# A change to a kernel

A Trainium2 kernel in raw Bass. Each change is traced through the code before it is run; then its result is given, and at the end why.

## The inputs

From the reference program:

~~~python
D_MODEL = 1024
BATCH = 1
SEQ = 1024
DEPTH = 1
MIX_WIDTH = D_MODEL
POOL_WINDOWS = (2, 4, 8, 16)
N_POOL_GROUPS = 4
POOL_WIDTH = D_MODEL // 4
POOL_GROUP = POOL_WIDTH // N_POOL_GROUPS
CONV_WIDTH = D_MODEL // 4
CONV_HEADS = 4
CONV_K = 3
HEAD_DIM = 64
N_Q_HEADS = (D_MODEL // 2) // HEAD_DIM
N_KV_HEADS = 2
GQA_GROUP = N_Q_HEADS // N_KV_HEADS
Q_WIDTH = N_Q_HEADS * HEAD_DIM
KV_WIDTH = N_KV_HEADS * HEAD_DIM
WINDOW = 128
BLOCK = 128
IN_SIZES = (POOL_WIDTH, CONV_WIDTH, CONV_WIDTH, CONV_WIDTH, Q_WIDTH, KV_WIDTH, KV_WIDTH)
IN_WIDTH = POOL_WIDTH + 3 * CONV_WIDTH + Q_WIDTH + 2 * KV_WIDTH
D_FF = 2816
EPS = 1e-6
NEG_INF = -1e30
kernel_name = "hybrid_pool_conv_swa_sink_block"
_drawn_inputs = setup_inputs
def setup_inputs(seed: int = 0) -> dict:
    key = jax.random.key(seed)
    ks = jax.random.split(key, 16)
    f32 = jnp.float32
    def nrm(k, shape, scale):
        return jax.random.normal(k, shape, f32) * scale
    def gain(k, width):
        return 1.0 + 0.1 * jax.random.normal(k, (DEPTH, width), f32)
    return {
        "x": nrm(ks[0], (BATCH, SEQ, D_MODEL), 1.0),
        "norm_mix_pre": gain(ks[1], D_MODEL),
        "w_in": nrm(ks[2], (DEPTH, D_MODEL, IN_WIDTH), D_MODEL ** -0.5),
        "pool_w": nrm(ks[3], (DEPTH, N_POOL_GROUPS, POOL_GROUP, POOL_GROUP), POOL_GROUP ** -0.5),
        "pool_scale": gain(ks[4], POOL_WIDTH),
        "conv_w": nrm(ks[5], (DEPTH, CONV_K, CONV_WIDTH), CONV_K ** -0.5),
        "attn_sinks": nrm(ks[6], (DEPTH, N_Q_HEADS), 0.5),
        "w_o": nrm(ks[7], (DEPTH, MIX_WIDTH, D_MODEL), MIX_WIDTH ** -0.5),
        "norm_mix_post": gain(ks[8], D_MODEL),
        "norm_ffn_pre": gain(ks[9], D_MODEL),
        "ffn_w_up": nrm(ks[10], (DEPTH, D_MODEL, 2 * D_FF), D_MODEL ** -0.5),
        "ffn_conv_w": nrm(ks[11], (DEPTH, CONV_K, 2 * D_FF), CONV_K ** -0.5),
        "ffn_conv_b": nrm(ks[12], (DEPTH, 2 * D_FF), 0.02),
        "ffn_w_down": nrm(ks[13], (DEPTH, D_FF, D_MODEL), D_FF ** -0.5),
        "norm_ffn_post": gain(ks[14], D_MODEL),
    }
def setup_inputs(seed=0):
    import zlib
    import numpy as np
    out = dict(_drawn_inputs(seed))
    spreads = {}
    factors = {'attn_sinks': 8.0, 'ffn_conv_b': 3.532}
    for name, (base, spread) in spreads.items():
        noise = np.random.default_rng([zlib.crc32(name.encode()), seed]).standard_normal(out[name].shape)
        drawn = base * np.exp(spread * noise) if base else spread * noise
        out[name] = __import__('jax').numpy.asarray(drawn.astype(out[name].dtype))
    for name, factor in factors.items():
        out[name] = (out[name] * factor).astype(out[name].dtype)
    return out
~~~

## The kernel

This version passes the check below. Parts that the changes do not touch are left out, as marked.

~~~python
from contextlib import ExitStack
import concourse.bass as bass
import numpy as np
from concourse import mybir
F32 = mybir.dt.float32
F32R = mybir.dt.float32r
U32 = mybir.dt.uint32
ALU = mybir.AluOpType
ACT = mybir.ActivationFunctionType
AX = mybir.AxisListType
P = 128
SEQ = 1024
DM = 1024
KD = DM // P
NT = SEQ // P
HALF = 512
IN_W = 1792
NIN = IN_W // P
DFF = 2816
NF = DFF // P
# ... lines 21 to 27 left out
RAW = 4
SPLIT = 2
W_O0 = NIN
UP0 = W_O0 + KD
# ... lines 32 to 39 left out
PLAIN = 1
SEVEN = NF - PLAIN
# ... lines 42 to 46 left out
DOWN_RING = 6
LEAD = 2
TAIL = 4
RING = 6
ENTRY_LAST = (4, 5, 6, 7)
def build(nc, consts, x, norm_mix_pre, w_in, pool_w, pool_scale, conv_w, attn_sinks, w_o,
# ... lines 53 to 65 left out
    w_up_v = ffn_w_up[0].rearrange("(k p) c -> p k c", p=P)
    NC = consts.shape[1]
    ctx = ExitStack()
    with ctx:
        def alloc(stack, name, shape, dt=F32):
            return stack.enter_context(nc.sbuf_tensor(name, shape, dt))
        def sem(name):
            return ctx.enter_context(nc.semaphore(name))
# ... lines 74 to 137 left out
        xb2.close()
        xc = ExitStack()
        gain_b = alloc(xc, "gain_b", [P, DM])
        mhi_even = alloc(xc, "mhi_even", [P, KD, P], F32R)
        xres = alloc(xc, "xres", [P, DM])
        mlo_even = alloc(xc, "mlo_even", [P, KD, P], F32R)
        x2b = alloc(xc, "x2b", [P, 2, DM])
        mhi_odd = alloc(xc, "mhi_odd", [P, KD, P], F32R)
        mlo_odd = alloc(xc, "mlo_odd", [P, KD, P], F32R)
        hrow_c = alloc(xc, "hrow_c", [P, DM])
        mhi, mlo = (mhi_even, mhi_odd), (mlo_even, mlo_odd)
        xc.close()
        x1.close()
        x2_ = ExitStack()
        r_hi = [alloc(x2_, f"r_hi{i}", [P, 4, 4, P], F32R) for i in range(4)]
        r_lo = [alloc(x2_, f"r_lo{i}", [P, 4, 4, P], F32R) for i in range(4)]
        w2hi = alloc(x2_, "w2hi", [P, 2, DM], F32R)
        w2lo = alloc(x2_, "w2lo", [P, 2, DM], F32R)
        w_sums = alloc(x2_, "w_sums", [P, 4, HALF])
# ... lines 157 to 162 stand in the diff
        x2a.close()
        x3_ = ExitStack()
        dhi = alloc(x3_, "dhi", [P, 2, DM], F32R)
        dlo = alloc(x3_, "dlo", [P, 2, DM], F32R)
        x3_.close()
        r_raw = {0: wraw[:, 0:2, :].rearrange("p s (h c) -> p (s h) c", h=2),
                 2: wraw[:, 2:4, :].rearrange("p s (h c) -> p (s h) c", h=2),
                 1: r_full[1][:, :, :], 3: r_full[3][:, :, :]}
        act_sum = cst[:, 0:HALF]
        v_chan = pool_d[:, 1, :]
        ps = ctx.enter_context(nc.psum_tensor("ps", [P, 8, HALF], F32))
        def banks(b, n=2):
            return ps[:, b:b + n, :].rearrange("p b c -> p (b c)")
# ... lines 176 to 181 left out
        def pool_sc(i):
            return par_a[:, 4 * NF + i:4 * NF + i + 1]
        def conv_tap(j, c):
            at = 4 * NF + 2 + 2 * j + c
            return par_a[:, at:at + 1]
        def ffn_tap(j, f):
            return par_b[:, bass.ds(f, 1)] if j == 2 else par_a[:, bass.ds(2 * NF * j + f, 1)]
        def ffn_bias(f):
            return par_b[:, bass.ds(2 * NF + f, 1)]
# ... lines 191 to 198 left out
        landed = [sem(f"w_landed{i}") for i in range(RAW)]
# ... lines 200 to 204 left out
        w_copied = sem("down_weight_blocks_copied")
        w_summed = sem("down_weight_blocks_added")
# ... lines 207 to 212 stand in the diff
        par_turned = sem("params_transposed")
        par_ok = sem("params_ready")
# ... lines 215 to 217 left out
        rstd_ready = sem("rstd_ready")
        hrow_ready = sem("hrow_ready")
        turned = sem("hrow_transposed")
        ht_rounded = sem("ht_rounded")
        ht_split = sem("ht_split")
# ... lines 223 to 250 left out
        wo_done = sem("wo_done")
        wo_norm = sem("wo_normed")
        x2_ready = sem("x2_ready")
        up_done = sem("up_done")
        neg_ready = sem("neg_bias_ready")
        quartered = sem("h2_quarters_added")
        r_taken = sem("h2_differences_taken_from_psum")
        r_made = sem("h2_differences_made")
        r_rounded = sem("h2_differences_rounded")
        r_split = sem("h2_differences_split")
        summed = sem("weight_sums_made")
        u_rounded = sem("weight_entries_rounded")
        u_split = sem("weight_entries_split")
        seven_done = sem("seven_products_done")
# ... lines 265 to 297 left out
        def buffer_saved(engine, p):
            engine.wait_ge(act_saved[p % 2], saved(p))
            if p >= HK:
                engine.wait_ge(act_added[p % 2], added(p))
        def sum_saved_of(engine, p):
            if p < HK:
                engine.wait_ge(sum_saved, 48 * (p + 1))
            else:
                engine.wait_ge(sum_added, 16 * (p + 1 - HK))
        def step_place(s, lo):
            at = s % DOWN_RING
            return (((w2lo if lo else w2hi), (wlo if lo else whi), (dlo if lo else dhi))[at // 2])[:, at % 2, :]
        def step_raw(s):
# ... lines 311 to 316 stand in the diff
            return hi[:, tiles, ks, :]
        def entry(q, i, lo):
            at = (4 * q + i) % RING
            if at < 2:
                return (w2lo if lo else w2hi)[:, at, :].rearrange("p (h c) -> p h c", h=2)
            if at < 4:
                return (wlo if lo else whi)[:, at - 2, :].rearrange("p (h c) -> p h c", h=2)
# ... lines 324 to 329 stand in the diff
            b = 4 * (pair % 2)
            return b, b + 1, b + 2, b + 3
        @block.sync
        def _(sp):
            def buffer_free(n):
                if not isinstance(n, int) or n >= RAW:
                    sp.wait_ge(w_split, n - RAW + 1)
            def load_in(n):
                c = IN_ORDER[n]
                buffer_free(n)
                sp.dma_start(wraw[:, n % RAW, :].rearrange("p (k c) -> p k c", k=KD),
                             w_in_v[:, :, c * P:(c + 1) * P]).then_inc(landed[n % RAW], 16)
            def load_wo(k):
                n = W_O0 + k
                buffer_free(n)
                sp.dma_start(wraw[:, n % RAW, :], w_o[0, k * P:(k + 1) * P, :])\
                  .then_inc(landed[n % RAW], 16)
            def load_up(n, slot, pair, val):
                buffer_free(n)
                sp.dma_start(wraw[:, slot, :].rearrange("p (k c) -> p k c", k=KD),
                             w_up_v[:, :, bass.ds(pair * P + val * DFF, P)])\
                  .then_inc(landed[slot], 16)
            def load_step(s):
                i, k = divmod(s, HK)
                if s < RAW:
                    sp.wait_ge(u_split, 4 * (SEVEN - 2 + s // 2) + 4)
                else:
                    sp.wait_ge(d_split, s - RAW + 1)
# ... lines 358 to 360 left out
                if s == HK:
                    for p in (NF - 2, NF - 1):
                        sp.wait_ge(act_saved[p % 2], saved(p))
                if s == 2 * HK:
                    for p in (NF - 2, NF - 1):
# ... lines 366 to 378 left out
                raw = step_raw(s)
                sp.dma_start(wraw[:, raw, 0:HALF], act_src).then_inc(down_landed[raw], 16)
                sp.dma_start(wraw[:, raw, HALF:], w_src).then_inc(down_landed[raw], 16)
# ... lines 382 to 391 stand in the diff
                                 w_up_v[:, :, p * P + val * DFF:(p + 1) * P + val * DFF])\
                      .then_inc(landed[up_slot(n)], 16)
# ... lines 394 to 404 left out
            def load_x(t):
                if t >= 3:
                    sp.wait_ge(hrow_ready, t - 2)
# ... lines 408 to 411 left out
            sp.dma_start(gain_a[:, :], norm_mix_pre.broadcast_to([P, DM])).then_inc(gain_in, 16)
# ... lines 413 to 421 left out
            sp.dma_start(par_rows[0:4 * NF, 0, :], taps[0:4 * NF, :]).then_inc(params_in, 16)
# ... lines 423 to 426 left out
            sp.dma_start(par_rows[0:2 * NF, 1, :], taps[4 * NF:6 * NF, :])\
              .then_inc(params_in, 16)
            sp.dma_start(par_rows[2 * NF:4 * NF, 1, :],
                         ffn_conv_b[0].rearrange("(f p) -> f p", p=P)).then_inc(params_in, 16)
            sp.dma_start(sinks[:, :], attn_sinks.broadcast_to([P, NH])).then_inc(params_in, 16)
            for n in range(RAW, 6):
                load_in(n)
            sp.wait_ge(hrow_ready, NT)
            sp.dma_start(gain_a[:, :], norm_mix_post.broadcast_to([P, DM]))\
# ... lines 436 to 438 left out
            for k in range(KD):
# ... lines 440 to 443 left out
            sp.dma_start(gain_b[:, :], norm_ffn_pre.broadcast_to([P, DM]))\
              .then_inc(gains_mix_in, 16)
            sp.dma_start(xres[:, :], x_d[0:P, :]).then_inc(xres_in, 16)
# ... lines 447 to 452 stand in the diff
                if t < NT - 1:
                    sp.dma_start(xres[:, :], x_d[(t + 1) * P:(t + 2) * P, :])\
                      .then_inc(xres_in, 16)
# ... lines 456 to 462 stand in the diff
            for s in range(RAW):
                load_step(s)
            save_act(NF - 3)
            save_act(NF - 2)
            for s in range(RAW, 2 * RAW):
                load_step(s)
            save_act(NF - 1)
            for s in range(2 * RAW, STEPS):
# ... lines 471 to 491 left out
        def _(pool):
# ... lines 493 to 509 left out
            pool.wait_ge(ht_split, NT)
# ... lines 511 to 524 left out
            def whole_quarter(i, out):
                hi, lo = (block_of(h, i).rearrange("p t k c -> p t (k c)") for h in (h2hi, h2lo))
                pool.tensor_tensor(r_full[out][:, :, :], hi, lo, ALU.add).then_inc(quartered, 1)
            def sum_weights(q):
                pair = PLAIN + q
# ... lines 530 to 536 stand in the diff
                                   raw[:, 2:3, :].broadcast_to([P, 2, HALF]), ALU.add)\
                    .then_inc(summed, 1)
                pool.wait_ge(summed, 3 * q + 1)
                pool.tensor_tensor(w_sums[:, 2, :], w_sums[:, 1, :], raw[:, 0, :], ALU.add)\
                    .then_inc(summed, 1)
                pool.wait_ge(summed, 3 * q + 2)
                pool.tensor_tensor(w_sums[:, 3, :], w_sums[:, 2, :], raw[:, 1, :], ALU.add)\
                    .then_inc(summed, 1)
# ... lines 545 to 553 stand in the diff
                pool.wait_ge(act_ready, p + 1)
                pool.wait_ge(act_saved[k % 2], saved(k))
# ... lines 556 to 558 left out
                        .then_inc(act_added[j], 16)
                pool.wait_ge(sum_ready, p + 1)
# ... lines 561 to 566 stand in the diff
                                   max_dma_last_dim=4 * HALF).then_inc(w_summed, 16)
                if PLAIN + q - 2 >= HK:
                    add_act(PLAIN + q - 2)
            add_act(NF - 2)
            add_act(NF - 1)
            for t in range(4):
                root(3 * NT + t, 3 * NT + 1 + t)
            for t in range(4):
# ... lines 575 to 580 left out
                pool.tensor_scalar(meansq[:, i:i + 1], sumsq[:, i:i + 1], 1.0 / DM, EPS,
# ... lines 582 to 586 left out
        def _(act):
            def round_weight(base, q, hi, slot):
                n = base + RAW * q
                act.wait_ge(landed[base % RAW], 16 * (base // RAW + 1 + q))
# ... lines 591 to 603 left out
            def round_h(i, hi):
                act.wait_ge(turned, i + 1)
                if NT <= i < NT + 4:
                    act.wait_ge(w_split, W_O0 + KD)
                    act.activation(r_raw[0][:, i - NT, :], ps[:, turn_banks(i)[0], :], ACT.Copy)
                elif i >= NT + 4:
                    act.wait_ge(w_split, UP0 + 2)
                    act.activation(r_raw[2][:, i - NT - 4, :], ps[:, turn_banks(i)[0], :], ACT.Copy)
                act.activation(hi[:, i % NT, :, :].rearrange("p k c -> p (k c)"),
                               banks(*turn_banks(i)), ACT.Copy).then_inc(ht_rounded, 1)
# ... lines 614 to 631 left out
            src = take(0)
# ... lines 633 to 637 left out
            act.activation(v_chan, take(1), ACT.Copy).then_inc(v_ready, 1)
            round_ring(3)
            def round_q(j):
                src = take(use_of[2 + j])
# ... lines 642 to 664 left out
            def copy_attended(u):
                act.wait_ge(pv_done, u + 1)
                b, kv = UNIT[u]
                act.activation(mix_att[:, b, kv, 0:2, :].rearrange("p k c -> p (k c)"),
                               ps[:, 7, 0:2 * P], ACT.Copy).then_inc(pv_out, 1)
            def copy_pooled(i):
                act.wait_ge(pool_mixed, i + 1)
                act.activation(mix_pc[:, :, i, :], banks(4).rearrange("p (t c) -> p t c", t=NT),
                               ACT.Copy, scale=pool_sc(i)).then_inc(pool_out, 1)
            def evacuate(s):
                if s < 0:
                    round_q(3)
                elif s < 2:
# ... lines 678 to 681 left out
                    act.activation(pool_u[:, PAD:], take(7 + s), ACT.Copy).then_inc(pool_in, 1)
                elif s % 3 == 2:
# ... lines 684 to 687 left out
                    act.activation(gate_y[:, :], take(7 + s), ACT.Copy).then_inc(gate_in, 1)
            def start_conv(c):
                act.wait_ge(conv_v, c + 1)
                act.activation(gate_y[:, :], conv_in[:, :], ACT.Copy,
                               scale=conv_tap(2, c)).then_inc(conv_y, 1)
            act.wait_ge(par_ok, 3)
            for u in range(UNITS):
# ... lines 695 to 707 left out
                    copy_pooled(POOL_SLOT.index(u))
                if u == 8:
# ... lines 710 to 715 stand in the diff
                act.activation(mhi[t % 2][:, 0:4, :], mix_pc[:, t, :, :], ACT.Copy)
                act.activation(mhi[t % 2][:, 4:8, :].rearrange("p (v k) c -> p v (k c)", v=2),
                               mix_att[:, t, :, 0:2, :].rearrange("p v k c -> p v (k c)"),
                               ACT.Copy).then_inc(mix_rounded, 1)
# ... lines 720 to 734 left out
            for k in range(4, KD):
                round_wo(k)
            act.wait_ge(mix_conv, 3)
            for t in range(NT):
                src = wo_bank(t)
                act.wait_ge(wo_done, t + 1)
                if t >= 2:
                    act.wait_ge(x2_saved[t % 2], 16 * (t // 2))
                act.activation(x2b[:, t % 2, :], banks(src), ACT.Square,
# ... lines 744 to 749 left out
                act.activation(hrow_c[:, :], x2b[:, t % 2, :], ACT.Square,
                               accum_out=sumsq[:, NT + 2 * t + 1:NT + 2 * t + 2])\
# ... lines 752 to 757 stand in the diff
                if val == 0:
                    act.activation(yg[:, p % 2, :], banks(4 * (p % 2)), ACT.Identity,
                                   bias=ffn_bias(p), scale=ffn_tap(2, p)).then_inc(yg_started, 1)
                else:
                    act.activation(yv[:, p % 2, :], banks(4 * (p % 2) + 2), ACT.Identity,
                                   bias=ffn_bias(p + NF), scale=ffn_tap(2, p + NF))\
                       .then_inc(yv_started, 1)
            def start_silu(p):
                act.wait_ge(up_freed, 2 * p + 1)
# ... lines 767 to 796 stand in the diff
                act.wait_ge(seven_done, 7 * q + which + 1)
                if which == 0 and pair >= 2:
# ... lines 799 to 803 left out
                act.activation(out, ps[:, (v0, g1, v0)[which], :], ACT.Copy).then_inc(kept, 1)
            def start_gate(q):
                pair = PLAIN + q
                act.wait_ge(seven_done, 7 * q + 6)
# ... lines 808 to 810 left out
            def start_value(q):
                pair = PLAIN + q
                act.wait_ge(seven_done, 7 * q + 7)
                act.wait_ge(folded, 3 * q + 3)
                act.activation(yv[:, pair % 2, :], banks(4 * (pair % 2) + 2), ACT.Identity,
                               bias=neg_bias[:, pair:pair + 1], scale=ffn_tap(2, pair + NF))\
                   .then_inc(yv_started, 1)
            def round_step(s):
                i = s // HK
                before = s - DOWN_RING
                if s < 2:
                    act.wait_ge(seven_done, 7 * (SEVEN - 2) + 6 + s)
                elif s < 4:
                    act.wait_ge(seven_done, 7 * (SEVEN - 1) + 2 + s)
                elif s < DOWN_RING:
                    act.wait_ge(seven_done, 7 * SEVEN)
                elif before % HK >= HK - LEAD:
                    act.wait_ge(bank_done, 4 * (before // HK + 1))
                else:
                    act.wait_ge(step_done, (HK - LEAD) * (before // HK) + before % HK + 1)
                act.wait_ge(down_landed[step_raw(s)], 32 * (s // RAW + 1))
                hi, raw = step_place(s, False), wraw[:, step_raw(s), :]
                if i == NEGATED:
                    act.activation(hi[:, 0:HALF], raw[:, 0:HALF], ACT.Copy, scale=-1.0)
                    act.activation(hi[:, HALF:], raw[:, HALF:], ACT.Copy).then_inc(d_rounded, 1)
                else:
                    act.activation(hi, raw, ACT.Copy).then_inc(d_rounded, 1)
            def copy_product(i, t):
                out = {0: ffb[:, t, 0:HALF], 1: ffa[:, t, 0:HALF], 3: ffa[:, t, HALF:]}[i]
                act.wait_ge(bank_done, 4 * i + t + 1)
                act.activation(out, ps[:, t, :], ACT.Copy).then_inc(part_copied, 1)
            def square(src, total, seen):
                if seen > 0:
                    act.wait_ge(squared, 3 * NT + seen)
# ... lines 845 to 875 stand in the diff
                        round_step(s)
                start_gate(q)
            start_value(SEVEN - 1)
            start_silu(NF - 1)
# ... lines 880 to 895 left out
        def _(dve):
# ... lines 897 to 901 left out
            def low_weight(base, q, hi, lo, slot):
                n = base + RAW * q
                dve.wait_ge(w_rounded, n + 1)
                dve.tensor_tensor(lo[:, slot, :], wraw[:, base % RAW, :], hi[:, slot, :],
                                  ALU.subtract).then_inc(w_split, 1)
            def low_ring(n):
                r = n if n < W_O0 else n - KD
                low_weight(n, 0, whi, wlo, r % SPLIT)
            def norm_x(t):
# ... lines 911 to 913 left out
                dve.scalar_tensor_tensor(hrow_a[:, t % 2, :], xin[:, t % 3, :], rstd[:, t:t + 1],
                                         gain_a[:, :], ALU.mult, ALU.mult)\
                   .then_inc(hrow_ready, 1)
            def low_h(i, hi, lo):
                dve.wait_ge(ht_rounded, i + 1)
                flat = "p k c -> p (k c)"
                dve.tensor_tensor(lo[:, i % NT, :, :].rearrange(flat), banks(*turn_banks(i)),
                                  hi[:, i % NT, :, :].rearrange(flat), ALU.subtract)\
                   .then_inc(ht_split, 1)
# ... lines 923 to 929 stand in the diff
            norm_x(1)
            low_ring(0)
# ... lines 932 to 946 left out
            src = take(0)
# ... lines 948 to 958 left out
            dve.tensor_copy(par_a[:, :], ps[:, 6, 0:4 * NF + 8]).then_inc(par_ok, 1)
            dve.tensor_copy(par_b[:, :], ps[:, 7, 0:4 * NF]).then_inc(par_ok, 1)
# ... lines 961 to 965 left out
            def low_q(j):
                src = take(use_of[2 + j])
# ... lines 968 to 1034 left out
            def pool_means(i):
# ... lines 1036 to 1044 left out
                dve.tensor_tensor(pool_d[:, i, 0:PAD], pool_d[:, i, 0:PAD],
                                  pool_u[:, PAD:2 * PAD], ALU.subtract).then_inc(pool_ready, 1)
# ... lines 1047 to 1066 left out
            def mixer_work(u):
# ... lines 1068 to 1075 left out
                elif s == 0:
                    pool_means(0)
                elif s == 1:
                    longer_sums()
                elif s % 3 == 0 and s > 0:
                    conv_taps((s - 2) // 3)
            for u in range(UNITS):
# ... lines 1083 to 1092 left out
                if 4 <= u < 9:
                    norm_probs(u)
# ... lines 1095 to 1100 stand in the diff
                dve.wait_ge(mix_rounded, t + 1)
                dve.tensor_tensor(mlo[t % 2][:, 0:4, :], mix_pc[:, t, :, :],
                                  mhi[t % 2][:, 0:4, :], ALU.subtract)
                parts = [m[t % 2][:, 4:8, :].rearrange("p (v k) c -> p v (k c)", v=2)
                         for m in (mlo, mhi)]
                dve.tensor_tensor(parts[0], mix_att[:, t, :, 0:2, :]
                                  .rearrange("p v k c -> p v (k c)"), parts[1], ALU.subtract)\
# ... lines 1108 to 1118 left out
            for k in range(1, KD):
                low_wo(k)
            dve.wait_ge(gains_mix_in, 32)
            for t in range(NT):
# ... lines 1123 to 1136 left out
                dve.wait_ge(rstd_ready, i + 2)
                dve.scalar_tensor_tensor(hrow_c[:, :], rows, rstd[:, i + 1:i + 2], gain_b[:, :],
# ... lines 1139 to 1144 stand in the diff
                                                   y[:, 1:], ALU.mult, ALU.add))
                dve.scalar_tensor_tensor(y[:, 2:], src[:, :SEQ - 2], ffn_tap(0, f), y[:, 2:],
                                         ALU.mult, ALU.add).then_inc(up_freed, 1)
            def low_step(s):
                dve.wait_ge(d_rounded, s + 1)
                hi, lo, raw = step_place(s, False), step_place(s, True), wraw[:, step_raw(s), :]
                if s // HK == NEGATED:
                    dve.scalar_tensor_tensor(lo[:, 0:HALF], raw[:, 0:HALF], -1.0, hi[:, 0:HALF],
                                             ALU.mult, ALU.subtract)
                    dve.tensor_tensor(lo[:, HALF:], raw[:, HALF:], hi[:, HALF:], ALU.subtract)\
                       .then_inc(d_split, 1)
                else:
                    dve.tensor_tensor(lo, raw, hi, ALU.subtract).then_inc(d_split, 1)
# ... lines 1158 to 1160 left out
            def value_taps(p):
                dve.wait_ge(yv_started, p + 1)
                add_taps(yv[:, p % 2, :], banks(4 * (p % 2) + 2), p + NF)
            def gate_value(p, sign):
# ... lines 1165 to 1177 left out
                if p >= 1:
                    sum_saved_of(dve, p - 1)
# ... lines 1180 to 1202 stand in the diff
                dve.wait_ge(seven_done, 7 * q + 4 + which)
                dve.wait_ge(kept, 3 * q + 1 + which)
# ... lines 1205 to 1225 stand in the diff
                if q >= 1:
# ... lines 1227 to 1236 stand in the diff
                    fold(q, 0)
                    low_entry(q + 1, 2)
                    fold(q, 1)
                    low_entry(q + 1, 3)
                else:
                    fold(q, 0)
                    low_step(0)
                    low_step(1)
# ... lines 1245 to 1251 stand in the diff
            def add_product(i, t):
                left, right = ffb[:, t, 0:HALF], ffb[:, t, HALF:]
# ... lines 1254 to 1257 left out
                elif i == 4:
                    dve.wait_ge(part_added, 4 + 2 * t)
                    dve.scalar_tensor_tensor(right, ps[:, t, :], -1.0, right, ALU.mult, ALU.subtract)\
# ... lines 1261 to 1263 left out
                    dve.scalar_tensor_tensor(ps[:, 4 + t, :], right, -1.0, ffa[:, t, HALF:],
                                             ALU.mult, ALU.subtract).then_inc(part_added, 1)
# ... lines 1266 to 1299 left out
        def _(pe):
# ... lines 1301 to 1305 left out
            def turn(i, rows):
                pe.wait_ge(hrow_ready, i + 1)
# ... lines 1308 to 1312 left out
            def turn_x(t):
                if t >= 2:
                    pe.wait_ge(ht_split, t - 1)
# ... lines 1316 to 1338 left out
            for pair in range(NT // 2):
                tiles = slice(2 * pair, 2 * pair + 2)
                pe.wait_ge(ht_split, 2 * pair + 2)
# ... lines 1342 to 1353 left out
            pe.transpose(ps[:, 7, 0:4 * NF], par_rows[0:4 * NF, 1, :],
                         ident[0:4 * NF, 0:4 * NF]).then_inc(par_turned, 1)
# ... lines 1356 to 1456 left out
            def first_two_tiles():
# ... lines 1458 to 1467 left out
                for t in range(2):
                    for k in range(KD // 2, KD):
# ... lines 1470 to 1472 left out
                    last.then_inc(wo_done, 1)
            def out_project(t, ks):
# ... lines 1475 to 1478 left out
                if ks[-1] == KD - 1:
                    last.then_inc(wo_done, 1)
            def turn_x2(t):
                if t == 0:
                    pe.wait_ge(conv_v, 2)
                elif t == 1:
                    pe.wait_ge(pv_out, UNITS)
# ... lines 1486 to 1492 stand in the diff
            turn_x2(0)
            out_project(2, range(4, KD))
            turn_x2(1)
            for t in range(3, NT):
                out_project(t, range(KD))
                turn_x2(t - 1)
            def up(i, c, ks=range(KD)):
                return channels(2 * (i % 4) + c, i % 2, h2hi, h2lo, half_of(c), ks)
            pe.wait_ge(wo_norm, NT - 1)
            pe.wait_ge(ht_split, NT + 4)
            pe.wait_ge(w_split, UP0 + 1)
# ... lines 1504 to 1510 stand in the diff
            pe.wait_ge(ht_split, 2 * NT)
            up(0, 1).then_inc(up_done, 1)
            up(1, 1).then_inc(up_done, 1)
            def seventh(q, s, i, half, hi, lo, bank, fresh):
                pe.wait_ge(u_split, 4 * q + i + 1)
                w_hi, w_lo = entry(q, i, False), entry(q, i, True)
                acc = ps[:, bank, :].rearrange("p (t c) -> p t c", t=4)
                for k in range(4):
                    w = slice(k * P, (k + 1) * P)
                    last = product(acc, w_hi[:, half, w], w_lo[:, half, w], hi[:, :, k, :],
                                   lo[:, :, k, :], fresh and k == 0, k == 3, True)
                last.then_inc(seven_done, 1)
            for q in range(SEVEN):
# ... lines 1524 to 1535 stand in the diff
                pe.wait_ge(kept, 3 * q + 1)
                seventh(q, 3, 2, 0, r_hi[1], r_lo[1], v0, False)
                seventh(q, 4, 0, 1, block_of(h2hi, 1), block_of(h2lo, 1), g0, True)
                pe.wait_ge(kept, 3 * q + 3)
                seventh(q, 5, 1, 0, r_hi[2], r_lo[2], v0, False)
                seventh(q, 6, 2, 1, block_of(h2hi, 2), block_of(h2lo, 2), g1, False)
                if q == 0:
                    pe.wait_ge(r_split, 4)
                pe.wait_ge(folded, 3 * q + 2)
                seventh(q, 7, 3, 0, r_hi[3], r_lo[3], v0, False)
            def down_free(i, t):
                if i in (0, 2) and t == 0:
                    pe.wait_ge(up_freed, 2 * NF - (i == 0) * 2)
                elif i in (1, 3, 4):
                    pe.wait_ge(part_copied, {1: 0, 3: 4, 4: 8}[i] + t + 1)
                elif i == 5:
                    pe.wait_ge(part_added, 4 + 2 * t + 1)
                elif i == 6:
                    pe.wait_ge(part_added, 4 + 2 * t + 2)
            for i, (_, bank, fresh) in enumerate(DOWN_PRODUCTS):
# ... lines 1556 to 1558 left out
                for ks in groups:
                    for t in range(4):
# ... lines 1561 to 1563 left out
                        for k in ks:
# ... lines 1565 to 1567 left out
                            hi, lo = step_place(s, False), step_place(s, True)
# ... lines 1569 to 1600 left out
~~~

## The check

Each version is built for the chip and then run in the instruction-level simulator with its race detector on. The run must end, and the outputs must be finite and agree with the reference within bounds. A version can fail by a data race, a semaphore race, a deadlock, NaN or inf, wrong values, a read of memory that it has not written, or a refusal by the build. The simulator fills memory that was never written with NaN and refuses most reads of bytes that still belong to an earlier tile.

## Change 1, to the kernel above

~~~diff
--- before.py
+++ after.py
@@ -157,6 +157,10 @@
         yg = alloc(x2_, "yg", [P, 2, SEQ])
         yv = alloc(x2_, "yv", [P, 2, SEQ])
         x2_.close()
+        x2w = ExitStack()
+        alloc(x2w, "under_w_second", [P, 3 * 4 * HALF])
+        w_second = alloc(x2w, "w_second", [P, 2, DM])
+        x2w.close()
         x2a = ExitStack()
         alloc(x2a, "under_r_made", [P, 4 * 4 * HALF])
         r_full = [alloc(x2a, f"r_full{i}", [P, 4, HALF]) for i in range(4)]
@@ -207,6 +211,7 @@
         down_landed = [sem(f"down_landed{i}") for i in range(RAW)]
         x2_in = [sem(f"x2_in{i}") for i in range(4)]
         out_saved = [sem(f"out_saved{i}") for i in range(4)]
+        second_in = sem("second_pair_landed")
         w_rounded = sem("w_rounded")
         w_split = sem("w_split")
         set_ = sem("small_consts_set")
@@ -311,6 +316,12 @@
             return (DOWN0 + s + 2) % RAW
         def up_slot(n):
             return n % RAW if n < UP0 + 2 else (n + 2) % RAW
+        def up_landed(engine, n):
+            pair = (n - UP0) // 2
+            if pair == 1:
+                engine.wait_ge(second_in, 32)
+            else:
+                engine.wait_ge(landed[up_slot(n)], 16 * (n // RAW + 1 - (pair % 2)))
         def block_of(hi, i):
             tiles, ks = ((slice(0, 4), slice(0, 4)), (slice(0, 4), slice(4, 8)),
                          (slice(4, 8), slice(4, 8)))[i]
@@ -324,6 +335,8 @@
             t = 4 + 2 * (at - 4)
             return (h2lo if lo else h2hi)[:, t:t + 2, 0:4, :].rearrange("p t k c -> p t (k c)")
         def raw_blocks(pair):
+            if pair == 1:
+                return w_second[:, :, :].rearrange("p s (h c) -> p (s h) c", h=2)
             s = up_slot(UP0 + 2 * pair)
             return wraw[:, s:s + 2, :].rearrange("p s (h c) -> p (s h) c", h=2)
         def pair_banks(pair):
@@ -382,10 +395,11 @@
             def load_pair(p):
                 for val in range(2):
                     n = UP0 + 2 * p + val
-                    if p <= 2:
-                        sp.wait_ge(r_split, p)
-                        if p == 2:
-                            sp.wait_ge(r_made, 1)
+                    if p == 2:
+                        sp.wait_ge(r_split, 1)
+                        sp.wait_ge(r_made, 1)
+                    elif p == 3:
+                        sp.wait_ge(r_split, 2)
                     else:
                         sp.wait_ge(u_split, 4 * (p - 2 - PLAIN) + 4)
                     sp.dma_start(wraw[:, up_slot(n), :].rearrange("p (k c) -> p k c", k=KD),
@@ -447,6 +461,12 @@
             for n in range(UP0, UP0 + 2):
                 load_up(n, n % RAW, (n - UP0) // 2, (n - UP0) % 2)
             for t in range(NT):
+                if t == NT - 1:
+                    sp.wait_ge(wo_done, NT)
+                    for val in range(2):
+                        sp.dma_start(w_second[:, val, :].rearrange("p (k c) -> p k c", k=KD),
+                                     w_up_v[:, :, P + val * DFF:2 * P + val * DFF])\
+                          .then_inc(second_in, 16)
                 sp.wait_ge(x2_ready, t + 1)
                 sp.dma_start(x2_dram[t * P:(t + 1) * P, :], x2b[:, t % 2, :])\
                   .then_inc(x2_saved[t % 2], 16)
@@ -456,7 +476,7 @@
             sp.wait_ge(hrow_ready, 2 * NT)
             sp.dma_start(gain_a[:, :], norm_ffn_post.broadcast_to([P, DM]))\
               .then_inc(gain_out_in, 16)
-            for p in range(1, NF):
+            for p in range(2, NF):
                 load_pair(p)
                 if p >= 3:
                     save_act(p - 3)
@@ -530,7 +550,7 @@
                 raw = raw_blocks(pair)
                 for val in range(2):
                     n = UP0 + 2 * pair + val
-                    pool.wait_ge(landed[up_slot(n)], 16 * (n // RAW + 1))
+                    up_landed(pool, n)
                 if q >= 1:
                     pool.wait_ge(u_split, 4 * q - 1)
                 pool.tensor_tensor(w_sums[:, 0:2, :], raw[:, 0:4:3, :],
@@ -545,9 +565,6 @@
             pool.wait_ge(wo_done, NT)
             for q in x2_saved:
                 pool.wait_ge(q, 16 * NT // 2)
-            whole_quarter(1, 3)
-            pool.wait_ge(ht_split, 2 * NT)
-            whole_quarter(2, 1)
             def add_act(p):
                 k, j = p - HK, p % 2
                 rows = slice(k * P, (k + 1) * P)
@@ -561,6 +578,10 @@
                 pool.dma_start(r_dram[4][rows, :], act_sum, accum_op=ALU.add).then_inc(sum_added, 16)
             for q in range(SEVEN):
                 sum_weights(q)
+                if q == 0:
+                    pool.wait_ge(ht_split, 2 * NT)
+                    whole_quarter(2, 1)
+                    whole_quarter(1, 3)
                 if q == 5:
                     pool.wait_ge(w_summed, 48)
                     pool.dma_start(s_dram[4][:, :], s_dram[2][:, :], accum_op=ALU.add,
@@ -710,6 +731,24 @@
                     evacuate(2)
             def round_wo(k):
                 round_weight(W_O0 + k, 0, wo_hi, k)
+            def round_entry(q, i):
+                pair = PLAIN + q
+                before = 4 * q + i - RING
+                if before >= 0:
+                    act.wait_ge(seven_done, 7 * (before // 4) + ENTRY_LAST[before % 4])
+                elif (4 * q + i) % RING >= 2:
+                    act.wait_ge(up_done, 2 * PLAIN)
+                if i in (0, 3):
+                    n = UP0 + 2 * pair + (i == 3)
+                    up_landed(act, n)
+                    raw = raw_blocks(pair)
+                    src = raw[:, 0:2, :] if i == 0 else raw[:, 3:4, :]
+                else:
+                    act.wait_ge(summed, 3 * q + (1 if i == 1 else 3))
+                    src = w_sums[:, 0:2, :] if i == 1 else w_sums[:, 2:4, :]
+                out = entry(q, i, False)
+                act.activation(out[:, 0:1, :] if i == 3 else out, src, ACT.Copy)\
+                   .then_inc(u_rounded, 1)
             def round_mix(t):
                 if t >= 2:
                     act.wait_ge(wo_done, t - 1)
@@ -752,6 +791,8 @@
                    .then_inc(squared, 1)
                 if t in (3, 4):
                     round_ring(UP0 + t - 3)
+            act.wait_ge(hrow_ready, 2 * NT)
+            round_entry(0, 0)
             round_h(2 * NT - 1, h2hi)
             def start_plain(p, val):
                 act.wait_ge(up_done, 2 * p + val + 1)
@@ -767,30 +808,12 @@
                 act.activation(yg[:, p % 2, :], yg[:, p % 2, :], ACT.Silu).then_inc(silu_done, 1)
             def round_difference(i):
                 if i in (0, 2):
-                    act.wait_ge(r_taken, 4)
+                    act.wait_ge(r_taken, 8)
                 else:
                     act.wait_ge(r_made, 1 + i // 2)
                 act.activation(r_hi[i][:, :, :, :].rearrange("p t k c -> p (t k c)"),
                                r_raw[i].rearrange("p t c -> p (t c)"),
                                ACT.Copy).then_inc(r_rounded, 1)
-            def round_entry(q, i):
-                pair = PLAIN + q
-                before = 4 * q + i - RING
-                if before >= 0:
-                    act.wait_ge(seven_done, 7 * (before // 4) + ENTRY_LAST[before % 4])
-                elif (4 * q + i) % RING >= 2:
-                    act.wait_ge(up_done, 2 * PLAIN)
-                if i in (0, 3):
-                    n = UP0 + 2 * pair + (i == 3)
-                    act.wait_ge(landed[up_slot(n)], 16 * (n // RAW + 1))
-                    raw = raw_blocks(pair)
-                    src = raw[:, 0:2, :] if i == 0 else raw[:, 3:4, :]
-                else:
-                    act.wait_ge(summed, 3 * q + (1 if i == 1 else 3))
-                    src = w_sums[:, 0:2, :] if i == 1 else w_sums[:, 2:4, :]
-                out = entry(q, i, False)
-                act.activation(out[:, 0:1, :] if i == 3 else out, src, ACT.Copy)\
-                   .then_inc(u_rounded, 1)
             def keep(q, which):
                 pair = PLAIN + q
                 g0, g1, v0, v1 = pair_banks(pair)
@@ -845,31 +868,33 @@
                 act.activation(src[1], src[0], ACT.Square, accum_out=total).then_inc(squared, 1)
             for q in x2_saved:
                 act.wait_ge(q, 16 * NT // 2)
+            round_entry(0, 1)
             act.wait_ge(neg_ready, 1)
+            round_difference(0)
             round_difference(2)
-            round_difference(0)
             start_plain(0, 0)
-            round_entry(0, 0)
             round_difference(1)
-            for i in range(1, 4):
-                round_entry(0, i)
-            round_difference(3)
+            round_entry(0, 2)
+            round_entry(0, 3)
             keep(0, 0)
             start_plain(0, 1)
             keep(0, 1)
+            act.wait_ge(u_split, 4)
+            round_difference(3)
             keep(0, 2)
+            round_entry(1, 0)
+            round_entry(1, 1)
             start_silu(0)
             for q in range(SEVEN):
                 if q >= 1:
                     start_value(q - 1)
                     start_silu(PLAIN + q - 1)
-                if q + 1 < SEVEN:
-                    round_entry(q + 1, 0)
-                if q >= 1:
+                    if q + 1 < SEVEN:
+                        round_entry(q + 1, 0)
                     for which in range(3):
                         keep(q, which)
                 if q + 1 < SEVEN:
-                    for i in range(1, 4):
+                    for i in range(1 if q else 2, 4):
                         round_entry(q + 1, i)
                 else:
                     for s in range(4):
@@ -923,7 +948,7 @@
                 if i >= NT + 4:
                     t, b = i - NT - 4, turn_banks(i)[0]
                     dve.tensor_tensor(r_raw[0][:, t, :], r_raw[0][:, t, :], ps[:, b, :],
-                                      ALU.subtract)
+                                      ALU.subtract).then_inc(r_taken, 1)
                     dve.tensor_tensor(r_raw[2][:, t, :], ps[:, b + 1, :], r_raw[2][:, t, :],
                                       ALU.subtract).then_inc(r_taken, 1)
             norm_x(0)
@@ -1095,6 +1120,18 @@
                 mixer_work(u)
                 if u in (0, 1, 3) or u >= 9:
                     norm_probs(u)
+            def low_entry(q, i):
+                dve.wait_ge(u_rounded, 4 * q + i + 1)
+                hi, lo = entry(q, i, False), entry(q, i, True)
+                raw = raw_blocks(PLAIN + q)
+                if i == 0:
+                    src = raw[:, 0:2, :]
+                elif i == 3:
+                    src, hi, lo = raw[:, 3:4, :], hi[:, 0:1, :], lo[:, 0:1, :]
+                else:
+                    dve.wait_ge(summed, 3 * q + (1 if i == 1 else 3))
+                    src = w_sums[:, 2 * i - 2:2 * i, :]
+                dve.tensor_tensor(lo, src, hi, ALU.subtract).then_inc(u_split, 1)
             def low_wo(k):
                 low_weight(W_O0 + k, 0, wo_hi, wo_lo, k)
             def low_mix(t):
@@ -1139,6 +1176,7 @@
                                          ALU.mult, ALU.mult).then_inc(hrow_ready, 1)
                 if t in (3, 4):
                     low_ring(UP0 + t - 3)
+            low_entry(0, 0)
             low_h(2 * NT - 1, h2hi, h2lo)
             def add_taps(y, src, f):
                 finish_step(dve.scalar_tensor_tensor(y[:, 1:], src[:, :SEQ - 1], ffn_tap(1, f),
@@ -1180,23 +1218,11 @@
                 dve.tensor_tensor(act_sum, y[:, far], y[:, near],
                                   ALU.add if p < HK else ALU.subtract).then_inc(sum_ready, 1)
             def low_difference(i):
-                dve.wait_ge(r_rounded, {2: 1, 0: 2, 1: 3, 3: 4}[i])
+                dve.wait_ge(r_rounded, {0: 1, 2: 2, 1: 3, 3: 4}[i])
                 dve.tensor_tensor(r_lo[i][:, :, :, :].rearrange("p t k c -> p (t k c)"),
                                   r_raw[i].rearrange("p t c -> p (t c)"),
                                   r_hi[i][:, :, :, :].rearrange("p t k c -> p (t k c)"),
                                   ALU.subtract).then_inc(r_split, 1)
-            def low_entry(q, i):
-                dve.wait_ge(u_rounded, 4 * q + i + 1)
-                hi, lo = entry(q, i, False), entry(q, i, True)
-                raw = raw_blocks(PLAIN + q)
-                if i == 0:
-                    src = raw[:, 0:2, :]
-                elif i == 3:
-                    src, hi, lo = raw[:, 3:4, :], hi[:, 0:1, :], lo[:, 0:1, :]
-                else:
-                    dve.wait_ge(summed, 3 * q + (1 if i == 1 else 3))
-                    src = w_sums[:, 2 * i - 2:2 * i, :]
-                dve.tensor_tensor(lo, src, hi, ALU.subtract).then_inc(u_split, 1)
             def fold(q, which):
                 pair = PLAIN + q
                 g0, g1, v0, v1 = pair_banks(pair)
@@ -1205,21 +1231,25 @@
                 part = (yg[:, pair % 2, 0:HALF], yg[:, pair % 2, HALF:], yv[:, pair % 2, 0:HALF])[which]
                 dve.tensor_tensor(ps[:, (g0, v1, g1)[which], :], ps[:, (g0, v0, g1)[which], :], part,
                                   ALU.add).then_inc(folded, 1)
-            low_difference(2)
+            low_entry(0, 1)
             low_difference(0)
-            dve.wait_ge(quartered, 2)
+            dve.wait_ge(quartered, 1)
             dve.scalar_tensor_tensor(r_raw[1], r_raw[0], -1.0, r_raw[1], ALU.mult, ALU.subtract)\
                .then_inc(r_made, 1)
+            low_difference(2)
+            low_difference(1)
+            low_entry(0, 2)
             dve.wait_ge(r_made, 1)
+            dve.wait_ge(quartered, 2)
             dve.scalar_tensor_tensor(r_raw[3], r_raw[1], -1.0, r_raw[3], ALU.mult, ALU.subtract)\
                .then_inc(r_made, 1)
-            low_entry(0, 0)
-            low_difference(1)
-            low_entry(0, 1)
-            low_entry(0, 2)
             low_entry(0, 3)
             low_difference(3)
             gate_taps(0)
+            fold(0, 0)
+            fold(0, 1)
+            low_entry(1, 0)
+            low_entry(1, 1)
             value_taps(0)
             gate_value(0, 1.0)
             for q in range(SEVEN):
@@ -1227,10 +1257,9 @@
                     value_taps(PLAIN + q - 1)
                     gate_value(PLAIN + q - 1, -1.0)
                 if q == 0:
-                    fold(q, 0)
-                    fold(q, 1)
-                    for i in range(4):
-                        low_entry(q + 1, i)
+                    fold(0, 2)
+                    low_entry(1, 2)
+                    low_entry(1, 3)
                 elif q + 1 < SEVEN:
                     low_entry(q + 1, 0)
                     low_entry(q + 1, 1)
@@ -1245,7 +1274,8 @@
                     fold(q, 1)
                     low_step(2)
                     low_step(3)
-                fold(q, 2)
+                if q:
+                    fold(q, 2)
                 gate_taps(PLAIN + q)
             value_taps(NF - 1)
             gate_value(NF - 1, -1.0)
@@ -1486,7 +1516,7 @@
                 else:
                     pe.wait_ge(ht_split, NT + t - 1)
                 if t >= 6:
-                    pe.wait_ge(r_taken, t - 5)
+                    pe.wait_ge(r_taken, 2 * (t - 5))
                 turn(NT + t, hrow_c[:, :])
             first_two_tiles()
             out_project(2, range(0, 4))
@@ -1504,7 +1534,7 @@
             up(0, 0)
             pe.wait_ge(ht_split, 2 * NT - 1)
             pe.wait_ge(w_split, UP0 + 2)
-            pe.wait_ge(r_taken, 3)
+            pe.wait_ge(r_taken, 5)
             up(1, 0, range(0, 2))
             turn_x2(NT - 1)
             up(1, 0, range(2, KD))
@@ -1524,12 +1554,12 @@
                 pair = PLAIN + q
                 g0, g1, v0, v1 = pair_banks(pair)
                 if q == 0:
-                    pe.wait_ge(r_taken, 4)
+                    pe.wait_ge(r_taken, 8)
                 else:
                     pe.wait_ge(up_freed, 2 * pair - 2)
                 seventh(q, 1, 0, 0, block_of(h2hi, 0), block_of(h2lo, 0), v0, True)
                 if q == 0:
-                    pe.wait_ge(r_split, 2)
+                    pe.wait_ge(r_split, 1)
                 seventh(q, 2, 1, 1, r_hi[0], r_lo[0], g1, True)
                 if q == 0:
                     pe.wait_ge(r_split, 3)
~~~

### Trace

1. Hunks in order.
- Allocation: `w_second` sits 24 KiB into a reopened region. `second_in` is new.
- `up_landed`, `raw_blocks`: pair 1 moves to `w_second`, and later odd pairs wait for one landing fewer.
- `load_pair`: new waits for p = 2 and 3. The loop starts at 2, and pair 1 is loaded at t = 7 after `wo_done` NT.
- Pool: `sum_weights(0)` now precedes the quarters, and the quarters swap order.
- ACT: `round_entry(0, 0)` moves early, the differences go 0, 2, 1, 3, and a `u_split` 4 wait is added.
- DVE: `r_taken` counts twice per tile. `low_entry` is defined earlier. Differences, entries and folds are reordered.
- PE: the `r_taken` and `r_split` thresholds change.

2. Layout from the region base. `r_hi[0..3]` are [P,4,4,128] F32R, 8 KiB each, at 0 to 32 KiB. `r_lo[0..3]` are at 32 to 64 KiB, then `w2hi` 64, `w2lo` 72, `w_sums` 80, `yg` 88, `yv` 96. `under_w_second` is 6144 words = 24 KiB, so `w_second` is exactly `r_hi[3]`. `under_r_made` is 8192 words = 32 KiB, so `r_full[i]` is exactly `r_lo[i]`. Hence `r_raw[1]` is the storage of `r_lo[1]`, and `r_raw[3]` that of `r_lo[3]`.

3. Can `round_difference(3)` overwrite pair 1's weights too soon? ACT executes `act.wait_ge(u_split, 4)` first. The fourth split is `low_entry(0, 3)`, which needs `u_rounded` 4; `low_entry(0, 2)` needs `summed` 3. Every Pool, ACT and DVE reader of `w_second` has therefore finished. This closes.

4. Do the landing counts hold? UP0 = 14 + 8 = 22. Slot 2 receives n = 2, 6, 10, 14, 18, 22: six loads. Pair 3, n = 28, is now its seventh, and 16*(28//4 + 1 - 1) = 112 = 7*16. Pair 2, n = 26, slot 0: six earlier loads, and 16*(6+1) = 112. Pair 7, n = 36, asks 16*(9+1-1) = 144, its ninth (pairs 3, 5, 7 after six). `second_in` 32 needs both DMAs whole. The counts agree.

5. Is `wraw` free for the new loads? Pair 2 goes into slots 0 and 1, which hold `r_raw[0]`. It waits for `r_split` 1, now `low_difference(0)`, and `r_made` 1. Pair 3 goes into slots 2 and 3, which hold `r_raw[2]`, and waits for `r_split` 2, now `low_difference(2)`. Pair 4 waits for `u_split` 8, which ends pair 2. All close.

6. Early writes over the older tenants. The load into `w_second` waits for `wo_done` 8; `round_entry(0, 0)` waits for `hrow_ready` 16. Which older tensor lies under each is in left-out lines, so no finding rests there. `w_sums` is still written by Pool only after both `x2_saved` waits.

7. `r_taken` thresholds. `turn_x2` at t = 6 and 7 waits for 2 and 4 instead of 1 and 2, which is equivalent. `up(1, 0)` waits for 5, so only the first subtraction of tile 6, from `ps[:, b, :]`, is covered; the one from `b + 1` may still run. `up(1, 0)` writes bank 2. `turn_banks` is left out; with b = 2 the pending read is of bank 3 and does not collide. Nothing printed contradicts that. `up(1, 1)`, into bank 3, follows `ht_split` 16, which DVE issues after that subtraction.

8. Entry counters. ACT rounds (0,0), (0,1), (0,2), (0,3), (1,0), (1,1), then in q = 0 (1,2), (1,3), then q = 1 begins with (2,0). DVE follows the same order. Folds 0, 1, 2 for q = 0 each occur once because of `if q:`. PE's `r_split` 1, 3, 4 match the order 0, 2, 1, 3. ACT's wait for `u_split` 4 needs only `u_rounded` 4, issued earlier, and `quartered` 2 from Pool, so no cycle appears.

9. Pool order against DVE. `whole_quarter(2, 1)` comes first, so `quartered` 1 means `r_full[1]` is ready for the first `r_made`. `quartered` 2 means `r_full[3]` is ready. Correct.

10. New DVE order around the second made difference: `r_made` 1 writes `r_raw[1]`; `low_difference(2)`; `low_difference(1)`; `low_entry(0, 2)`; waits for `r_made` 1 and `quartered` 2; then `dve.scalar_tensor_tensor(r_raw[3], r_raw[1], -1.0, r_raw[3], ...)`. Does `r_raw[1]` still hold the difference? `low_difference(1)` writes `r_lo[1]`, at 40 to 48 KiB, the same bytes as `r_raw[1]`. The old order computed `r_raw[3]` before `low_difference(1)`. The new order reads bytes that now hold only the small rounding remainder of difference 1, so `r_raw[3]` becomes minus that remainder minus the quarter.

11. Is that later read ordered after the write? `low_difference(1)` raises `r_split` to 3. DVE then waits for `u_rounded` 3, `summed` 3, `r_made` 1 and `quartered` 2. ACT's `round_entry(0, 2)` waits for `up_done` and `summed`; Pool's quarters wait for `ht_split`; `r_made` 1 precedes the write. None of these follows `r_split` 3. The Trainium skill's VectorE page says the DRAIN does not make a same-engine read-after-write safe, and that a semaphore is the ordering. It also says one intervening op removed the stale read when measured, and `low_entry(0, 2)` intervenes, but that is a measurement of timing and not a wait. The kernel itself waits on its own engine's counters for such pairs: `pool.wait_ge(summed, 3 * q + 1)`, `dve.wait_ge(part_added, 4 + 2 * t)`, `dve.wait_ge(r_made, 1)`. The pair in step 10 has no wait that covers it.

12. Consequence if values alone were judged: `seventh(q, 7, 3, ...)` reads `r_hi[3]` and `r_lo[3]` for all seven-product pairs. A whole block difference would be missing, so the outputs would be finite and grossly wrong.

13. Weighing. The placement, landing counts, ring order and PE thresholds hold on the printed lines. One fault stands on every schedule: `low_difference(1)` overwrites the aliased `r_raw[1]` before its last use. It shows in at least two ways. The write and the following DVE read of the same bytes have no semaphore between them, which a race detector should meet during the run. If values alone were judged, the wrong values would appear at the final comparison. The forecast is a data race.

Verdict before the run: it fails with a data race (chance of passing: 4 in 100).

### Result

The version failed with a data race.

~~~text
RaceCondition: Single-core race (core 0)
WRITE(w_sums) without proper synchronization with prior op READ(x2b) which is DVE instruction #277, but this WRITE is only synchronized with DVE instructions through #273.
Prior Instruction I-2921 : DVE TensorScalarPtr wait:S[rstd_ready]>=24 out=[dt.float32@hrow_c_set:[[1024, 128], [1, 1024]]] in=[dt.float32@x2b_set+1024:[[2048, 128], [1, 1024]], dt.float32@rstd_set+23:[[32, 128], [1, 1]], dt.float32@gain_b_set:[[1024, 128], [1, 1024]]] op0=AluOpType.mult reverse0=False op1=AluOpType.mult reverse1=False apply_transpose=False is_tensor_scalar_addr=False is_scalar_tensor_tensor=True is_tensor_tensor_scan=False negate_second_output=False  update:S[hrow_ready]++1
Current Instruction I-738 :  PL TensorTensor wait:S[weight_sums_made]>=1 out=[dt.float32@w_sums_set+1024:[[2048, 128], [1, 512]]] in=[dt.float32@w_sums_set+512:[[2048, 128], [1, 512]], dt.float32@w_second_set:[[2048, 128], [1, 512]]] op=AluOpType.add  update:S[weight_sums_made]++1
~~~

## Trying a fix

Pool's third sum, `w_sums[:, 2, :]` (offset 1024), writes while DVE instruction #277 still reads `x2b[:, 1, :]` to make tile 7's `hrow_c`; `rstd` offset 23 is NT + 2*7 + 1. Pool is synchronized only through #273. The two tensors evidently share bytes. Before the change `pool.wait_ge(ht_split, 2 * NT)` preceded `sum_weights(0)`; moving it behind that call, together with moving pair 1's load ahead of SP's `hrow_ready` 2 * NT wait, removed the order, since `x2_saved` proves the stores, not DVE's later read. Pool needs `hrow_ready` 2 * NT, which keeps the sums ahead of the quarters. Step 10's separate slip remains: `low_difference(1)` overwrites `r_raw[1]` before the second difference reads it, so it must follow `r_made` 2.

~~~diff
--- before.py
+++ after.py
@@ -566,4 +566,5 @@
             for q in x2_saved:
                 pool.wait_ge(q, 16 * NT // 2)
+            pool.wait_ge(hrow_ready, 2 * NT)
             def add_act(p):
                 k, j = p - HK, p % 2
@@ -1238,5 +1239,4 @@
                .then_inc(r_made, 1)
             low_difference(2)
-            low_difference(1)
             low_entry(0, 2)
             dve.wait_ge(r_made, 1)
@@ -1244,4 +1244,6 @@
             dve.scalar_tensor_tensor(r_raw[3], r_raw[1], -1.0, r_raw[3], ALU.mult, ALU.subtract)\
                .then_inc(r_made, 1)
+            dve.wait_ge(r_made, 2)
+            low_difference(1)
             low_entry(0, 3)
             low_difference(3)
~~~

The sixteenth `hrow_ready` comes from the reported read itself, so every write of `w_sums` follows it. It needs no weight sum, so the wait adds no cycle. `low_difference(1)` still raises `r_split` to 3, and both quarters need only `sum_weights(0)` and `ht_split`. The chief risk is a further overlap in left-out lines, or the bank that `turn_banks` gives tile 6 beside the lowered `r_taken` 5. A pass is likelier than not. Chance of passing: 77 in 100.

The patched version passed the check.

The pass confirms the patch as a whole, in the simulator and not on a chip; no run tested the `low_difference(1)` move alone. The patch cures the reported race. Pool's first sum now also waits for tile 7's product, and `low_difference(1)` for the second quarter.

## Why change 1 failed

Rule, from the message and the code: a Pool write into bytes that an earlier DVE instruction reads needs a semaphore path from that read. Before the change, `low_h(2 * NT - 1, ...)`, which follows that read on DVE, raised the count Pool awaited. That `w_sums` and `x2b` share bytes rests on the message; lines that fix their addresses are left out.

A second rule, for the overwrite: an aliased operand needs its last use by any other instruction before the write, here with `dve.wait_ge(r_made, 2)` between the two.

On a chip, the Trainium skill's overview calls unsynced concurrent access by independent engines a real hazard: sums could replace the row being normalised. Not run.

The trace in hindsight. Right result by a wrong cause: steps 10, 11 and 13 rested on the `r_raw[1]` overwrite, not the reported pair. Step 6 came closest, then left the placement to left-out lines; its last sentence holds but is not enough, since `x2_saved` does not cover DVE's t = 7 read of `x2b`. Step 13 weighed only one fault, and the reported race is a second. I-738 precedes `quartered` 1 on Pool, hence precedes `low_difference(1)`.

The overwrite in step 10 is real by the allocations, and the patched version lacks it: `low_difference(1)` now follows `dve.wait_ge(r_made, 2)`. Whether the checker would flag step 11's pair stays open, not run. Step 7's bank b = 2 was a guess. The landing counts in step 4 recount correctly.

To carry over. When work moves ahead of a wait on its own queue, list every earlier read and write of the bytes it touches that the wait covered; a finished DMA save of a buffer does not by itself show that a compute engine has finished a read of it that comes after the instruction the save's queue had waited for.
